# A change to a kernel

A Trainium2 kernel in Tile for eight cores. Each change is traced through the code before it is run; then its result is given, and at the end why.

## The inputs

From the reference program:

~~~python
D_MODEL = 1024
BATCH = 1
SEQ = 2048
DEPTH = 1
DEC_BATCH = 1
DEC_SEQ = 1024
PAST_LEN = 128
CONV_WIDTH = 512
CONV_KERNEL = 31
N_HEADS = 4
HEAD_DIM = 64
V_DIM = 2 * HEAD_DIM
ATTN_WIDTH = N_HEADS * V_DIM
QK_WIDTH = N_HEADS * 2 * HEAD_DIM
ROPE_THETA = 10000.0
Q_BLOCK = 128
ALPHA = (2.0 * DEPTH) ** 0.25
BETA = (8.0 * DEPTH) ** -0.25
LN_EPS = 1e-5
SPLIT_SIZES = (CONV_WIDTH, CONV_WIDTH, CONV_WIDTH,
               QK_WIDTH, QK_WIDTH, ATTN_WIDTH,
               ATTN_WIDTH,
               D_MODEL, D_MODEL)
IN_WIDTH = sum(SPLIT_SIZES)
SPLIT_POINTS = tuple(int(v) for v in np.cumsum(SPLIT_SIZES)[:-1])
kernel_name = "hybrid_conformer_diffattn_encoder"
_first_inputs = setup_float32
_narrow_inputs = setup_float32
~~~

The reference program's inputs, by name, type and shape, before any split over the cores:

~~~text
x_prompt: bfloat16 [1, 2048, 1024]
x_sample: bfloat16 [1, 1024, 1024]
w_in: bfloat16 [1, 1024, 5632]
b_in: bfloat16 [1, 5632]
conv_dw: bfloat16 [1, 31, 512]
conv_dw_b: bfloat16 [1, 512]
conv_ln_g: bfloat16 [1, 512]
conv_ln_b: bfloat16 [1, 512]
w_conv_proj: bfloat16 [1, 512, 1024]
b_conv_proj: bfloat16 [1, 1024]
lam_q1: bfloat16 [1, 64]
lam_k1: bfloat16 [1, 64]
lam_q2: bfloat16 [1, 64]
lam_k2: bfloat16 [1, 64]
subln_g: bfloat16 [1, 128]
w_attn_o: bfloat16 [1, 512, 1024]
w_out: bfloat16 [1, 1024, 1024]
b_out: bfloat16 [1, 1024]
ln_g: bfloat16 [1, 1024]
ln_b: bfloat16 [1, 1024]
~~~

## The kernel

This version passes the check below. Parts that the changes do not touch are left out, as marked.

~~~python
import ml_dtypes
import numpy as np
import concourse.bass as bass
from concourse import mybir
from concourse.libnrt import PhysicalAddress, get_dma_mask_from_physical
from concourse.libnrt_rust import logical_to_physical_core_id
BF = mybir.dt.bfloat16
F32 = mybir.dt.float32
I32 = mybir.dt.int32
AF = mybir.ActivationFunctionType
ALU = mybir.AluOpType
X = mybir.AxisListType.X
NC = 8
SEQ, DSEQ, D = 2048, 1024, 1024
SP, SS = SEQ // NC, DSEQ // NC
T = SP + SS
HALO = 15
TH = T + 4 * HALO
TAPS = 31
CW = SP + 2 * HALO + SS + 2 * HALO
CN = CW - 2 * HALO
ALPHA = 2.0 ** 0.25
LAM_INIT = 0.2
EPS = 1e-5
OSC = 2.0 ** -20
OCLAMP = 3.0e19 * OSC
SSQ_MAX = 3.4028234663852886e38 * OSC * OSC
GROUPS = [list(range(8))]
C_GA, C_GB, C_CG, C_Q, C_K, C_V, C_AG, C_MC, C_MA = 0, 512, 1024, 1536, 2048, 2560, 3072, 3584, 4608
B_DWB, B_LNG, B_LNB, B_CP, B_SUB = 44, 48, 52, 56, 64
KS = 4 * SS
V1 = 4 * 129
VP = 2 * V1 + 4
ARMS = 512
SAFE = 64.0 * 60.0 * 60.0
def input_shard_spec():
    return {}
def _tables():
    bf = ml_dtypes.bfloat16
    inv = 1.0 / np.power(10000.0, np.arange(0, 64, 2, dtype=np.float32) / 64.0)
    inv128 = np.tile(inv, 4)
# ... lines 42 to 66 left out
def kernel(tc, ins, outs):
# ... lines 68 to 71 left out
    pid = nc.sync.partition_id()
    w_in = ins["w_in"][0]
    import contextlib
    with contextlib.ExitStack() as st:
        st.enter_context(tc.manual_schedule())
        def sbp(name, bufs=1):
            return st.enter_context(tc.sbuf_pool(name=name, bufs=bufs))
        cp = sbp("cp")
        wp = sbp("wp", 4)
        ep = sbp("ep", 4)
        tp = sbp("tp", 2)
        sp_ = sbp("small", 4)
        pg = st.enter_context(tc.psum_pool(name="pg", bufs=2))
        pss = st.enter_context(tc.psum_pool(name="pss", bufs=2))
        pso = st.enter_context(tc.psum_pool(name="pso", bufs=2))
        mode = [0, "gosgos"]
        def gt(dt=F32, n=512):
            k = mode[1][mode[0] % len(mode[1])]
            mode[0] += 1
            if k == "o":
                return pso.tile([128, n], dt, name="o")
            if k == "s":
                w = pss.tile([128, 2 * n], dt, name="s")
                return w[:, 0:n]
            return pg.tile([128, n], dt, name="g")
        xp, xs = ins["x_prompt"][0], ins["x_sample"][0]
        cst = cp.tile([128, 4, 128], BF, name="cst")
        nc.scalar.dma_start(out=cst[:], in_=cst_d[:])
        ident, perm, bones, omean = cst[:, 0, :], cst[:, 1, :], cst[:, 2, :], cst[:, 3, :]
        def wload(c0, q=None, parts=1):
            t = wp.tile([128, 8, 512], BF, name="w")
            src = w_in[:, c0:c0 + 512].rearrange("(a p) f -> p a f", p=128)
            n = 512 // parts
            for i in range(parts):
                (q or nc.sync).dma_start(out=t[:, :, i * n:(i + 1) * n], in_=src[:, :, i * n:(i + 1) * n])
            return t
        w_gb = wp.tile([128, 8, 512], BF, name="w")
        gsrc = w_in[:, C_GB:C_GB + 512].rearrange("(a p) f -> p a f", p=128)
        xn = cp.tile([128, 3, D], BF, name="xn")
        xh = ep.tile([128, D], BF, name="e")
# ... lines 112 to 121 left out
        brow = cp.tile([128, 128], BF, name="brow")
        nc.vector.memset(brow[:], 0.0)
        def rowload(r0, ap, n):
            nc.gpsimd.dma_start(out=brow[r0:r0 + n, :], in_=ap.rearrange("(n p) -> n p", p=128))
# ... lines 126 to 131 left out
        cdw = cp.tile([TAPS, 512], BF, name="cdw")
        nc.gpsimd.dma_start(out=cdw[:], in_=ins["conv_dw"][0])
        w_ga = wload(C_GA)
        tab = cp.tile([128, 2 * T + 64], BF, name="tab")
# ... lines 136 to 139 left out
        bcst = cp.tile([128, 512 + 3 * D], BF, name="bcst")
        nc.sync.dma_start(out=bcst[:, 0:512], in_=ins["b_in"][0, C_V:C_V + 512].partition_broadcast(128))
        lamv = cp.tile([128, 4, 64], BF, name="lamv")
        for i, n in enumerate(("lam_q1", "lam_k1", "lam_q2", "lam_k2")):
            nc.sync.dma_start(out=lamv[:, i, :], in_=ins[n][0].partition_broadcast(128))
        xT = cp.tile([128, 8, TH], BF, name="xT")
# ... lines 146 to 154 left out
        bT = cp.tile([128, 128], F32, name="bT")
        ps = gt(BF, 1024)
        nc.tensor.transpose(ps[:, 0:128], brow[:], ident)
        nc.vector.tensor_copy(bT[:], ps[:, 0:128])
        bTh = cp.tile([128, 128], F32, name="bTh")
        nc.vector.tensor_scalar(bTh[:], in0=bT[:], scalar1=0.5, scalar2=None, op0=ALU.mult)
        cw = cp.tile([128, 4, 32], F32, name="cw")
        ps = gt(BF, 1024)
# ... lines 163 to 165 left out
        agsc = cp.tile([128, 1], F32, name="agsc")
        nc.vector.tensor_scalar(agsc[:], in0=bT[:, B_SUB:B_SUB + 1], scalar1=0.5 * (1.0 - LAM_INIT), scalar2=None, op0=ALU.mult)
        agb = cp.tile([128, 4], F32, name="agb")
        nc.vector.tensor_scalar(agb[:], in0=bT[:, C_AG // 128:C_AG // 128 + 4], scalar1=agsc[:], scalar2=None, op0=ALU.mult)
        cgb = cp.tile([128, 4], F32, name="cgb")
        nc.vector.tensor_scalar(cgb[:], in0=bT[:, C_CG // 128:C_CG // 128 + 4], scalar1=0.25, scalar2=None, op0=ALU.mult)
        mhalf = cp.tile([128, 1], F32, name="mhalf")
        nc.gpsimd.memset(mhalf[:], -0.5)
        def lam_setup():
            lp = sp_.tile([128, 2, 64], F32, name="lp", bufs=1)
            nc.vector.tensor_tensor(lp[:, 0, :], lamv[:, 0, :], lamv[:, 1, :], op=ALU.mult)
            nc.vector.tensor_tensor(lp[:, 1, :], lamv[:, 2, :], lamv[:, 3, :], op=ALU.mult)
            ls = sp_.tile([128, 2], F32, name="ls")
            nc.vector.tensor_reduce(ls[:], in_=lp[:], axis=X, op=ALU.add)
            le = sp_.tile([128, 2], F32, name="le")
            nc.scalar.activation(out=le[:], in_=ls[:], func=AF.Exp)
            nlam = cp.tile([128, 2], F32, name="nlam")
# ... lines 183 to 186 left out
        def proj(wt, j, n):
            ps = gt()
            for k in range(8):
                nc.tensor.matmul(ps[:, 0:n], lhsT=wt[:, k, j * 128:(j + 1) * 128], rhs=xT[:, k, 0:n], start=k == 0, stop=k == 7)
            return ps
        def bcol(c0, j):
            return c0 // 128 + j
        u = cp.tile([128, 4, CW], BF, name="u")
        uh = cp.tile([128, 4, 60], BF, name="uh")
        def glu(a):
            ps = proj(w_gb, a, TH)
            tb = tp.tile([128, 512], F32, name="tb")
# ... lines 199 to 201 left out
            av = tp.tile([128, 512], F32, name="av")
# ... lines 203 to 209 left out
        accs = [tp.tile([128, CN], F32, name=f"acc{a}", bufs=1) for a in range(4)]
        def taps(eng, a, n=TAPS):
            acc = accs[a]
            for j in range(n):
                if j == 0:
                    eng.tensor_scalar(acc[:], in0=u[:, a, 0:CN], scalar1=cw[:, a, 0:1], scalar2=bT[:, B_DWB + a:B_DWB + a + 1], op0=ALU.mult, op1=ALU.add)
                else:
                    eng.scalar_tensor_tensor(acc[:], in0=u[:, a, j:j + CN], scalar=cw[:, a, j:j + 1], in1=acc[:], op0=ALU.mult, op1=ALU.add)
                yield
        vq = []
        def run(q, n):
            while n and q:
                g = q.pop(0)
                try:
                    next(g)
                    q.append(g)
                    n -= 1
                except StopIteration:
                    pass
        def vec(n):
            run(vq, n)
        payk = cp.tile([128, 4 * SP], BF, name="payk")
        payv = cp.tile([128, VP], BF, name="payv")
        pays = cp.tile([128, KS + V1], BF, name="pays")
        qT = cp.tile([128, 4, T], BF, name="qT")
        qst = cp.tile([128, 4], F32, name="qst")
        kP = cp.tile([128, NC, 4 * SP], BF, name="kP")
        vP = cp.tile([128, NC, VP], BF, name="vP")
        kvS = cp.tile([128, NC, KS + V1], BF, name="kvS")
# ... lines 239 to 242 left out
        def rope(wt, c0, h, dst, stat, eng):
            ps = proj(wt, h, T)
            kb = tp.tile([128, CN], BF, name="kb")
            i = bcol(c0, h)
            nc.scalar.activation(out=kb[:, 0:T], in_=ps[:, 0:T], func=AF.Identity, bias=bT[:, i:i + 1])
            t1 = tp.tile([128, CN], BF, name="t1")
# ... lines 249 to 252 left out
            t2 = tp.tile([128, CN], BF, name="t2")
# ... lines 254 to 257 left out
            sq = tp.tile([128, CN], BF, name="sq")
# ... lines 259 to 265 left out
        def vproj(t):
            ps = gt()
            for k in range(8):
                nc.tensor.matmul(ps[:], lhsT=xT[:, k, t * 128:(t + 1) * 128], rhs=w_v[:, k, :], start=k == 0, stop=k == 7)
            dst = pv3[:, t, :, 0:128] if t < 2 else ps3[:, :, 0:128]
            nc.vector.tensor_tensor(dst, ps[:].rearrange("p (h e) -> p h e", h=4), bcst[:, 0:512].rearrange("p (h e) -> p h e", h=4), op=ALU.add)
        kst = cp.tile([128, 4], F32, name="kst")
        b_out, ln_g, ln_b = (bcst[:, 512 + i * D:512 + (i + 1) * D] for i in range(3))
        nc.gpsimd.dma_start(out=b_out, in_=ins["b_out"][0].partition_broadcast(128))
        for a in range(4):
            glu(a)
            if a == 0:
                nc.vector.tensor_scalar(b_out, in0=b_out, scalar1=1.0 / ALPHA, scalar2=None, op0=ALU.mult)
                for t in range(3):
                    nc.gpsimd.tensor_tensor(xn[:, t, :], xn[:, t, :], b_out, op=ALU.add)
            else:
                vq.append(taps(nc.vector, a, TAPS))
                vec(4 if a < 3 else 2)
        w_q = wload(C_Q)
        w_cg = wload(C_CG)
# ... lines 286 to 293 left out
        with tc.collective(replica_groups=GROUPS, shared_outs=[kP[:], vP[:], kvS[:]], sems=3) as cc:
            incs = []
            def bcast(n, o, i):
                incs.append(cc.remote_dma_broadcast_einops(o[:], i[:], remote_sem=cc.sems[n], repeat="R p f -> S p R f"))
# ... lines 298 to 316 left out
            for n, o in enumerate((kP, vP, kvS)):
                cc.wait_inc(cc.sems[n], incs[n], acquire=[o[:]])
        for i, n in ((1, "ln_g"), (2, "ln_b")):
            nc.gpsimd.dma_start(out=bcst[:, 512 + i * D:512 + (i + 1) * D], in_=ins[n][0].partition_broadcast(128))
        dgs = {}
        def conv_diag(a):
            cwb = sp_.tile([128, TAPS, 1], BF, name="cwb", bufs=2)
            nc.vector.tensor_copy(cwb[:, :, 0], cw[:, a, 0:TAPS])
            dg = wp.tile([128, 4096], BF, name="w")
            dgs[a] = dg[:, 0:TAPS * 128].rearrange("p (j q) -> p j q", j=TAPS)
            nc.gpsimd.tensor_tensor(dgs[a], ident.unsqueeze(1).to_broadcast([128, TAPS, 128]), cwb[:].to_broadcast([128, TAPS, 128]), op=ALU.mult)
        def conv_pe(a):
            ps = gt()
            for j in range(TAPS):
                nc.tensor.matmul(ps[:, 0:CN], lhsT=dgs[a][:, j, :], rhs=u[:, a, j:j + CN], start=j == 0, stop=j == TAPS - 1)
            nc.scalar.activation(out=accs[a][:], in_=ps[:, 0:CN], func=AF.Identity, bias=bT[:, B_DWB + a:B_DWB + a + 1])
# ... lines 333 to 340 left out
        cg = cp.tile([128, 4, T], BF, name="cg")
        ag = cp.tile([128, 4, T], BF, name="ag")
        def gate(wt, c0, j, dst, hscale, hbias):
            ps = proj(wt, j, T)
            t = tp.tile([128, 512], F32, name="tb")
            i = bcol(c0, j)
            nc.scalar.activation(out=t[:, 0:T], in_=ps[:, 0:T], func=AF.Tanh, scale=0.5, bias=bTh[:, i:i + 1])
            hh = tp.tile([128, 512], F32, name="av")
            nc.scalar.activation(out=hh[:, 0:T], in_=ps[:, 0:T], func=AF.Identity, scale=hscale, bias=hbias)
            nc.vector.scalar_tensor_tensor(dst, in0=t[:, 0:T], scalar=1.0, in1=hh[:, 0:T], op0=ALU.add, op1=ALU.mult)
        sig = cp.tile([128, 16, T], BF, name="sig")
        oc = cp.tile([128, 3, 4, 128], F32, name="oc")
        ss = cp.tile([128, 3, 4], F32, name="ss")
        slow = cp.tile([128, 3, 4, 128], BF, name="slow")
        nc.gpsimd.memset(slow[:], 0.0)
        flagf = cp.tile([128, 1], F32, name="flagf")
        flk = []
        flagt = cp.tile([1, 1], I32, name="flagt")
        oT = cp.tile([128, 4, T], BF, name="oT")
        ones = cp.tile([1, 128], BF, name="ones")
        nc.gpsimd.memset(ones[:], 1.0)
        kP4 = kP[:].rearrange("p r (h t) -> p r h t", h=4)
        kS4 = kvS[:, :, 0:KS].rearrange("p r (h t) -> p r h t", h=4)
        vP5 = vP[:, :, 0:2 * V1].rearrange("p r (t h e) -> p r t h e", t=2, h=4)
        vS5 = kvS[:, :, KS:KS + V1].rearrange("p r (t h e) -> p r t h e", t=1, h=4)
        kmb = sp_.tile([128, 1], BF, name="kmb")
        def flag1():
            km = sp_.tile([128, 4], F32, name="km")
            nc.vector.tensor_reduce(km[:], in_=vP[:, :, 2 * V1:VP].rearrange("p r h -> p h r"), axis=X, op=ALU.max)
            nc.vector.tensor_tensor(km[:], km[:], qst[:], op=ALU.mult)
            km1 = sp_.tile([128, 1], F32, name="km1")
            nc.vector.tensor_reduce(km1[:], in_=km[:], axis=X, op=ALU.max)
            nc.vector.tensor_scalar(kmb[:], in0=km1[:], scalar1=1.02, scalar2=None, op0=ALU.mult)
        def flag2():
            psf = gt(BF, 1024)
            nc.tensor.transpose(psf[0:1, 0:128], kmb[:], ident)
            kmx = sp_.tile([1, 1], BF, name="kmx")
            nc.vector.tensor_reduce(kmx[:], in_=psf[0:1, 0:128], axis=X, op=ALU.max)
            nc.vector.tensor_scalar(flagt[:], in0=kmx[:], scalar1=SAFE, scalar2=None, op0=ALU.is_lt)
            flk.append(kmx)
        def flag3():
            psb = gt()
            nc.tensor.matmul(psb[:, 0:1], lhsT=ones[:], rhs=flk[0][:], start=True, stop=True)
            nc.vector.tensor_scalar(flagf[:], in0=psb[:, 0:1], scalar1=SAFE, scalar2=None, op0=ALU.is_lt)
        def geom(prompt):
            nq = SP if prompt else SS
            k4, v5 = (kP4, vP5) if prompt else (kS4, vS5)
            return nq, 0 if prompt else SP, k4, v5, nq // 128, 512 // nq
        def evac(o, eng):
            oe = tp.tile([128, 258], F32, name="oe")
            (nc.scalar.copy if eng else nc.vector.tensor_copy)(oe[:], o[:, 0:258])
            return oe
        def normalize(oe, t, h):
            o2 = oe[:].rearrange("p (c e) -> p c e", c=2)
            r = sp_.tile([128, 2], F32, name="r")
            nc.vector.reciprocal(r[:].rearrange("p (c o) -> p c o", o=1), o2[:, :, 128:129])
            nc.vector.tensor_tensor(r[:], r[:], nlam[:], op=ALU.mult)
            tmp = sp_.tile([128, 128], F32, name="otmp", bufs=2)
            nc.vector.tensor_scalar(tmp[:], in0=o2[:, 1, 0:128], scalar1=r[:, 1:2], scalar2=None, op0=ALU.mult)
            nc.vector.scalar_tensor_tensor(oc[:, t, h, :], in0=o2[:, 0, 0:128], scalar=r[:, 0:1], in1=tmp[:], op0=ALU.mult, op1=ALU.add)
            nc.vector.tensor_scalar(oc[:, t, h, :], in0=oc[:, t, h, :], scalar1=OCLAMP, scalar2=-OCLAMP, op0=ALU.min, op1=ALU.max)
        def fin_sq(t0, t1, h):
            for t in range(t0, t1):
                sq = sp_.tile([128, 128], F32, name="osq", bufs=2)
                nc.scalar.activation(out=sq[:], in_=oc[:, t, h, :], func=AF.Square, accum_out=ss[:, t, h:h + 1])
        fins = {}
        def fin_stat(t0, t1, h):
            n = t1 - t0
            fin = sp_.tile([128, 2], F32, name="fin")
            rr = sp_.tile([128, 2], F32, name="rr")
            nc.vector.tensor_scalar(fin[:, 0:n], in0=ss[:, t0:t1, h], scalar1=SSQ_MAX, scalar2=None, op0=ALU.is_le)
            nc.vector.tensor_scalar(rr[:, 0:n], in0=ss[:, t0:t1, h], scalar1=1.0 / 128.0, scalar2=EPS * OSC * OSC, op0=ALU.mult, op1=ALU.add)
            nc.gpsimd.tensor_tensor(rr[:, 0:n], rr[:, 0:n], mhalf[:].to_broadcast([128, n]), op=ALU.pow)
            fins[0] = (fin, rr)
        def fin_on(t0, t1, h, fast=True):
            fin, rr = fins[0]
            n = t1 - t0
            if fast:
                nc.vector.scalar_tensor_tensor(rr[:, 0:n], in0=rr[:, 0:n], scalar=flagf[:], in1=fin[:, 0:n], op0=ALU.mult, op1=ALU.mult)
                on = tp.tile([128, 2, 128], BF, name="on")
            else:
                nc.vector.tensor_tensor(rr[:, 0:n], rr[:, 0:n], fin[:, 0:n], op=ALU.mult)
                on = slow[:, t0:t1, h, :]
            for t in range(t0, t1):
                nc.gpsimd.tensor_scalar(on[:, t - t0, :], in0=oc[:, t, h, :], scalar1=rr[:, t - t0:t - t0 + 1], scalar2=None, op0=ALU.mult)
            fins[1] = on
        def fin_tr(t0, t1, h):
            on = fins[1]
            ps = gt()
            for t in range(t0, t1):
                o = ps[:, (t - t0) * 128:(t - t0 + 1) * 128]
                nc.tensor.matmul(o, lhsT=on[:, t - t0, :], rhs=ident, start=True, stop=False)
                nc.tensor.matmul(o, lhsT=slow[:, t, h, :], rhs=ident, start=False, stop=True)
            c = slice(t0 * 128, t1 * 128)
            nc.vector.tensor_tensor(oT[:, h, c], ps[:, 0:(t1 - t0) * 128], ag[:, h, c], op=ALU.mult)
        def fallback():
            flag = nc.values_load(flagt[0:1, 0:1], min_val=0, max_val=1)
            with tc.If(flag == 0):
                for prompt in (False, True):
# ... lines 440 to 443 left out
                    for h in range(4):
                        for qt in range(nqt):
                            o = pso.tile([128, 512], F32, name="o")
                            for c in range(2):
                                ch = slice(c * 64, c * 64 + 64)
                                lq = qT[ch, h, q0 + qt * 128:q0 + (qt + 1) * 128]
                                mx = sp_.tile([128, 4], F32, name="mx")
                                def scores(g):
                                    s = pg.tile([128, 512], F32, name="g")
                                    nc.tensor.matmul(s[:].rearrange("p (r t) -> p r t", r=nr), lhsT=lq, rhs=k4[ch, g * nr:(g + 1) * nr, h, :], start=True, stop=True)
                                    return s
# ... lines 455 to 457 left out
                                nm = sp_.tile([128, 1], F32, name="nm")
                                nc.vector.tensor_reduce(nm[:], in_=mx[:, 0:ng], axis=X, op=ALU.max)
                                nc.vector.tensor_scalar(nm[:], in0=nm[:], scalar1=-0.125, scalar2=None, op0=ALU.mult)
                                for g in range(ng):
                                    s = scores(g)
                                    e = ep.tile([128, 2, 512], BF, name="e")
                                    nc.scalar.activation(out=e[:, 0, :], in_=s[:], func=AF.Exp, scale=0.125, bias=nm[:])
                                    pt = pg.tile([128, 1024], BF, name="g")
# ... lines 466 to 468 left out
                                    for b in range(4):
                                        r, tt = g * nr + b // nqt, b % nqt
                                        nc.tensor.matmul(o[:, c * 129:(c + 1) * 129], lhsT=e[:, 1, b * 128:(b + 1) * 128], rhs=v5[:, r, tt, h, :], start=c == 0 and g == 0 and b == 0, stop=c == 1 and g == ng - 1 and b == 3, skip_group_check=True)
                            normalize(evac(o, 0), t0 + qt, h)
                        fin_sq(t0, t0 + nqt, h)
                        fin_stat(t0, t0 + nqt, h)
                        fin_on(t0, t0 + nqt, h, fast=False)
        conv_diag(0)
        wms = [wload(C_MC)]
# ... lines 478 to 508 left out
        qz = cp.tile([128, 4, T], BF, name="qz")
        nc.vector.tensor_scalar(qz[:], in0=qT[:], scalar1=flagf[:], scalar2=None, op0=ALU.mult)
        fallback()
        mode[1] = "g"
        mps = [None]
        def mgate_half(i):
            g = i // 2
            if i % 2 == 0:
                mps[0] = gt()
            ps = mps[0]
            for k in range(4 * (i % 2), 4 * (i % 2) + 4):
                nc.tensor.matmul(ps[:, 0:T], lhsT=wms[g // 4][:, k, (g % 4) * 128:(g % 4 + 1) * 128], rhs=xT[:, k, 0:T], start=k == 0, stop=k == 7)
            if i % 2 == 1:
                t = tp.tile([128, 512], F32, name="tb")
                c = bcol(C_MC, g)
                nc.scalar.activation(out=t[:, 0:T], in_=ps[:, 0:T], func=AF.Tanh, scale=0.5, bias=bTh[:, c:c + 1])
                nc.gpsimd.tensor_scalar(sig[:, g, :], in0=t[:, 0:T], scalar1=0.5, scalar2=0.5, op0=ALU.mult, op1=ALU.add)
        uf = u[:, :, 0:T]
        ln = {}
        def ln_copy():
            ln["cb"] = []
            for a in range(4):
                cb = tp.tile([128, CN], BF, name="t2" if a % 2 else "sq")
                nc.gpsimd.tensor_copy(cb[:], accs[a][:])
                ln["cb"].append(cb)
        def ln_mean():
            psm = gt()
            for a in range(4):
                nc.tensor.matmul(psm[:, 0:CN], lhsT=omean, rhs=ln["cb"][a][:], start=a == 0, stop=a == 3)
            mean = tp.tile([128, CN], F32, name="mean", bufs=1)
            nc.vector.tensor_copy(mean[:], psm[:, 0:CN])
            ln["mean"] = mean
            ln["sq"] = []
        def ln_sub(a):
            nc.vector.tensor_tensor(accs[a][:], accs[a][:], ln["mean"][:], op=ALU.subtract)
        def ln_sq(a):
            if True:
                sq = tp.tile([128, CN], BF, name="kb" if a % 2 else "t1")
                if a % 2:
                    nc.scalar.activation(out=sq[:], in_=accs[a][:], func=AF.Square)
                else:
                    nc.gpsimd.tensor_tensor(sq[:], accs[a][:], accs[a][:], op=ALU.mult)
                ln["sq"].append(sq)
        def ln_var():
            psv = gt()
            for s, o in enumerate((0, 128, SP + 30)):
                for a in range(4):
                    nc.tensor.matmul(psv[:, s:s + 1], lhsT=ln["sq"][a][:, o:o + 128], rhs=omean[:, 0:1], start=a == 0, stop=a == 3)
            rv = sp_.tile([128, 3], F32, name="rv")
            nc.vector.tensor_scalar(rv[:], in0=psv[:, 0:3], scalar1=EPS, scalar2=None, op0=ALU.add)
            nc.gpsimd.tensor_tensor(rv[:], rv[:], mhalf[:].to_broadcast([128, 3]), op=ALU.pow)
            ln["rv"] = rv
        def ln_diag():
            rv = ln["rv"]
            nc.vector.tensor_scalar(rv[:], in0=rv[:], scalar1=512.0, scalar2=None, op0=ALU.mult)
            ln["dr"] = []
            for s in range(3):
                dr = tp.tile([128, 128], BF, name="dr", bufs=3)
                nc.vector.tensor_scalar(dr[:], in0=ident, scalar1=rv[:, s:s + 1], scalar2=None, op0=ALU.mult)
                ln["dr"].append(dr)
        def ln_rstd():
            psr = gt()
            for s in range(3):
                nc.tensor.matmul(psr[:, s * 128:(s + 1) * 128], lhsT=omean, rhs=ln["dr"][s][:], start=True, stop=True)
            rst = tp.tile([128, T], BF, name="rst", bufs=1)
            nc.vector.tensor_copy(rst[:], psr[:, 0:T])
            ln["rst"] = rst
        def ln_hat(a):
            rst = ln["rst"]
            gcol, bc = bT[:, B_LNG + a:B_LNG + a + 1], bT[:, B_LNB + a:B_LNB + a + 1]
            xhat = tp.tile([128, T], BF, name="xhat")
            nc.vector.tensor_tensor(xhat[:, 0:SP], accs[a][:, 0:SP], rst[:, 0:SP], op=ALU.mult)
            nc.vector.tensor_tensor(xhat[:, SP:T], accs[a][:, SP + 30:CN], rst[:, SP:T], op=ALU.mult)
            hl = tp.tile([128, T], BF, name="hl", bufs=4)
            nc.vector.tensor_scalar(hl[:], in0=xhat[:], scalar1=gcol, scalar2=bc, op0=ALU.mult, op1=ALU.add)
            ln["hl", a] = hl
        def ln_tanh(a):
            hl = ln["hl", a]
            t = tp.tile([128, 512], F32, name="av")
            nc.scalar.activation(out=t[:, 0:T], in_=hl[:], func=AF.Tanh, scale=0.5)
            nc.vector.scalar_tensor_tensor(hl[:], in0=t[:, 0:T], scalar=1.0, in1=hl[:], op0=ALU.add, op1=ALU.mult)
            nc.vector.tensor_tensor(uf[:, a, :], hl[:], cg[:, a, :], op=ALU.mult)
        mc = sig[:, 0:8, :]
        wl = {}
        def load_cp():
            wl["cp"] = wp.tile([128, 4, D], BF, name="w")
            nc.sync.dma_start(out=wl["cp"][:], in_=ins["w_conv_proj"][0].rearrange("(a p) f -> p a f", p=128))
        def load_ao():
            wl["ao"] = wp.tile([128, 4, D], BF, name="w")
            nc.sync.dma_start(out=wl["ao"][:], in_=ins["w_attn_o"][0].rearrange("(a p) f -> p a f", p=128))
        def load_o(hf):
            wl[hf] = wp.tile([128, 8, 512], BF, name="w")
            nc.sync.dma_start(out=wl[hf][:], in_=ins["w_out"][0][:, hf * 512:(hf + 1) * 512].rearrange("(a p) f -> p a f", p=128))
        def yconv(d):
            ps = gt()
            for k in range(4):
                nc.tensor.matmul(ps[:, 0:T], lhsT=wl["cp"][:, k, d * 128:(d + 1) * 128], rhs=uf[:, k, :], start=k == 0, stop=k == 3)
            nc.vector.scalar_tensor_tensor(mc[:, d, :], in0=ps[:, 0:T], scalar=bT[:, B_CP + d:B_CP + d + 1], in1=sig[:, d, :], op0=ALU.add, op1=ALU.mult)
        mg = cp.tile([128, 8, T], BF, name="mg")
        def yattn_mm(d, c0, n):
            c = slice(c0, c0 + n)
            ps = gt()
            for k in range(4):
                nc.tensor.matmul(ps[:, 0:n], lhsT=wl["ao"][:, k, d * 128:(d + 1) * 128], rhs=oT[:, k, c], start=k == 0, stop=k == 3)
            ya = tp.tile([128, SP], BF, name="ya")
            nc.vector.tensor_tensor(ya[:, 0:n], ps[:, 0:n], sig[:, 8 + d, c], op=ALU.mult)
            return ya
        def yattn_add(ya, d, c0, n):
            c = slice(c0, c0 + n)
            nc.vector.tensor_tensor(mg[:, d, c], ya[:, 0:n], mc[:, d, c], op=ALU.add)
        def yattn(ds, c0, n):
            prev = None
            for d in ds:
                cur = yattn_mm(d, c0, n)
                if prev is not None:
                    yattn_add(prev, d - 1, c0, n)
                prev = cur
            yattn_add(prev, ds[-1], c0, n)
        epst = cp.tile([128, 1], F32, name="epst")
        nc.gpsimd.memset(epst[:], EPS)
        def out_mm(t):
            z = [tp.tile([128, 512], F32, name=n) for n in ("tb", "av")]
            bs = sp_.tile([128, 2, 6], F32, name="bs")
            for hf in range(2):
                ps = gt()
                for k in range(8):
                    nc.tensor.matmul(ps[:], lhsT=mg[:, k, t * 128:(t + 1) * 128], rhs=wl[hf][:, k, :], start=k == 0, stop=k == 7)
                nc.vector.scalar_tensor_tensor(z[hf][:], in0=xn[:, t, hf * 512:(hf + 1) * 512], scalar=ALPHA, in1=ps[:], op0=ALU.mult, op1=ALU.add)
                nc.vector.bn_stats(out=bs[:, hf, :], in_=z[hf][:])
            mv = sp_.tile([128, 2], F32, name="mv")
            nc.vector.bn_aggr(out=mv[:], in_=bs[:])
            rs = sp_.tile([128, 2], F32, name="rs")
            nc.scalar.activation(out=rs[:, 0:1], in_=mv[:, 1:2], func=AF.Sqrt, bias=epst[:])
            nc.vector.reciprocal(rs[:, 0:1], rs[:, 0:1])
            nc.vector.tensor_scalar(rs[:, 1:2], in0=mv[:, 0:1], scalar1=rs[:, 0:1], scalar2=-1.0, op0=ALU.mult, op1=ALU.mult)
            ob = ep.tile([128, D], BF, name="e")
            for hf in range(2):
                s = slice(hf * 512, (hf + 1) * 512)
                nc.scalar.activation(out=ob[:, s], in_=z[hf][:], func=AF.Identity, scale=rs[:, 0:1], bias=rs[:, 1:2])
            return ob
        def out_ln(ob):
            for a, b in ((0, 512), (512, 1024)):
                nc.vector.tensor_tensor(ob[:, a:b], ob[:, a:b], ln_g[:, a:b], op=ALU.mult)
            for a, b in ((0, 512), (512, 1024)):
                nc.vector.tensor_tensor(ob[:, a:b], ob[:, a:b], ln_b[:, a:b], op=ALU.add)
        gas = [x[:, :, 0:D] for x in (kP, vP, kvS)]
        def send(cc, obs):
            for arm in tc.SwitchCoreId([mybir.EngineType.Pool], n=ARMS):
                rank = arm.logical % NC
                chip = [logical_to_physical_core_id(arm.logical - rank + r, arm.node_id_4) for r in range(NC)]
                to = PhysicalAddress.from_phys(chip[0], node_id=arm.node_id_4)
                masks = [get_dma_mask_from_physical(p, chip[0]) for p in chip]
                for t, ob in obs:
                    cc.remote_dma(gas[t][:, rank, :], ob[:], remote_sem=cc.sems[t], pid=to.pnc, routing_id=to.rid, dma_engine_mask=masks[rank])
                if rank == 0:
                    for t, ob in obs:
                        cc.wait_inc(cc.sems[t], sum(m.bit_count() for m in masks), acquire=[gas[t]])
            for t, ob in obs:
                if t < 2:
                    dst = outs[0][0].rearrange("(r i p) f -> i p r f", r=NC, i=2)[t]
                else:
                    dst = outs[1][0].rearrange("(r p) f -> p r f", r=NC)
                nc.sync.dma_start(out=dst, in_=gas[t])
        later = {}
        def at(n, f, *a):
            later.setdefault(n, []).append((f, a))
        seq = [(False, h, g, 2) for h in range(4) for g in range(2)] + [(True, h, g, 8) for h in range(4) for g in range(8)]
        halves = [n for n, (p, h, g, ng) in enumerate(seq) if not p or g < 6]
        at(9, load_cp)
        at(17, load_ao)
        at(25, load_o, 0)
        at(33, load_o, 1)
        L0 = 24
        def conv_end():
            vec(200)
        at(L0, conv_end)
        at(L0, ln_copy)
        at(L0 + 2, ln_mean)
        for a in range(4):
            at(L0 + 2 + a // 2, ln_sub, a)
            at(L0 + 4 + a // 2, ln_sq, a)
        at(L0 + 6, ln_var)
        at(L0 + 8, ln_diag)
        at(L0 + 10, ln_rstd)
        for a in range(4):
            at(L0 + 11 + a, ln_hat, a)
            at(L0 + 12 + a, ln_tanh, a)
        def qk(n):
            prompt, h, g, ng = seq[n]
            nq, q0, k4, v5, nqt, per = geom(prompt)
            s = pss.tile([128, 2, per, nq], F32, name="s")
            for i in range(per):
                r, tt = divmod(g * per + i, nqt)
                for c in range(2):
                    nc.tensor.matmul(s[:, c, i, :], lhsT=k4[c * 64:c * 64 + 64, r, h, tt * 128:(tt + 1) * 128], rhs=qz[c * 64:c * 64 + 64, h, q0:q0 + nq], start=True, stop=True)
            e = ep.tile([128, 2, per, nq], BF, name="e")
            nc.scalar.activation(out=e[:], in_=s[:], func=AF.Exp, scale=0.125)
            return e
        os = {}
        def pv(n, e, now):
            prompt, h, g, ng = seq[n]
            nq, q0, k4, v5, nqt, per = geom(prompt)
            if g == 0:
                os[0] = [pso.tile([128, 512], F32, name="o") for _ in range(nqt)]
            for i in range(per):
                r, tt = divmod(g * per + i, nqt)
                for qt in range(nqt):
                    for c in range(2):
                        nc.tensor.matmul(os[0][qt][:, c * 129:(c + 1) * 129], lhsT=e[:, c, i, qt * 128:(qt + 1) * 128], rhs=v5[:, r, tt, h, :], start=g == 0 and i == 0 and c == 0, stop=g == ng - 1 and i == per - 1 and c == 1, skip_group_check=True)
            if g == ng - 1:
                t0 = 0 if prompt else 2
                oes = [evac(os[0][qt], qt) for qt in range(nqt)]
                for qt in range(nqt):
                    normalize(oes[qt], t0 + qt, h)
                for i, f in enumerate((fin_sq, fin_stat, fin_on, fin_tr)):
                    at(now + 1 + i + i // 3, f, t0, t0 + nqt, h)
        def events(n):
            for f, a in later.pop(n, []):
                f(*a)
        for n in range(0, len(seq), 2):
            e0 = qk(n)
            e1 = qk(n + 1)
            for i in (n, n + 1):
                if i in halves:
                    mgate_half(halves.index(i))
            events(n)
            pv(n, e0, n + 1)
            vec(2)
            events(n + 1)
            pv(n + 1, e1, n + 1)
            vec(2 if seq[n + 1][2] < seq[n + 1][3] - 2 else 3)
        n = len(seq) - 1
        mode[1] = "gs"
        for d in range(8):
            yconv(d)
            events(n + 1 + d)
        assert not later, later
        mode[1] = "gosgos"
        yattn(range(8), SP, SS)
        ob = out_mm(2)
        with tc.collective(replica_groups=GROUPS, shared_outs=gas, sems=3) as cc:
            yattn(range(0, 4), 0, SP)
            out_ln(ob)
            send(cc, [(2, ob)])
            yattn(range(4, 8), 0, SP)
            obs = []
            for t in range(2):
                ob = out_mm(t)
                out_ln(ob)
                obs.append((t, ob))
            send(cc, obs)
~~~

## The check

Each version is built for the chip and then run in the instruction-level simulator with its race detector on. The run must end, and the outputs must be finite and agree with the reference within bounds. A version can fail by a data race, a semaphore race, a deadlock, NaN or inf, wrong values, a read of memory that it has not written, or a refusal by the build. The simulator fills memory that was never written with NaN and refuses most reads of bytes that still belong to an earlier tile. Tile gives a tile its slot at its first write; tiles of one tag take their slots in the order in which the code first writes them, while other ready work may be reordered; a deadlock over slots is found when the kernel is built.

## Change 1, to the kernel above

~~~diff
--- before.py
+++ after.py
@@ -216,6 +216,20 @@
                 else:
                     eng.scalar_tensor_tensor(acc[:], in0=u[:, a, j:j + CN], scalar=cw[:, a, j:j + 1], in1=acc[:], op0=ALU.mult, op1=ALU.add)
                 yield
+        NPT = 14
+        accp = tp.tile([128, CN], F32, name="accp", bufs=1)
+        def pool_taps():
+            for j in range(TAPS - NPT, TAPS):
+                if j == TAPS - NPT:
+                    nc.gpsimd.tensor_scalar(accp[:], in0=u[:, 1, j:j + CN], scalar1=cw[:, 1, j:j + 1], scalar2=None, op0=ALU.mult)
+                else:
+                    pr = tp.tile([128, CN], F32, name="pr", bufs=1)
+                    nc.gpsimd.tensor_scalar(pr[:], in0=u[:, 1, j:j + CN], scalar1=cw[:, 1, j:j + 1], scalar2=None, op0=ALU.mult)
+                    nc.gpsimd.tensor_tensor(accp[:], accp[:], pr[:], op=ALU.add)
+                yield
+        pq = [pool_taps()]
+        def poolv(n):
+            run(pq, n)
         vq = []
         def run(q, n):
             while n and q:
@@ -279,7 +293,7 @@
                 for t in range(3):
                     nc.gpsimd.tensor_tensor(xn[:, t, :], xn[:, t, :], b_out, op=ALU.add)
             else:
-                vq.append(taps(nc.vector, a, TAPS))
+                vq.append(taps(nc.vector, a, TAPS - NPT if a == 1 else TAPS))
                 vec(4 if a < 3 else 2)
         w_q = wload(C_Q)
         w_cg = wload(C_CG)
@@ -386,12 +400,8 @@
             nq = SP if prompt else SS
             k4, v5 = (kP4, vP5) if prompt else (kS4, vS5)
             return nq, 0 if prompt else SP, k4, v5, nq // 128, 512 // nq
-        def evac(o, eng):
-            oe = tp.tile([128, 258], F32, name="oe")
-            (nc.scalar.copy if eng else nc.vector.tensor_copy)(oe[:], o[:, 0:258])
-            return oe
         def normalize(oe, t, h):
-            o2 = oe[:].rearrange("p (c e) -> p c e", c=2)
+            o2 = oe[:, 0:258].rearrange("p (c e) -> p c e", c=2)
             r = sp_.tile([128, 2], F32, name="r")
             nc.vector.reciprocal(r[:].rearrange("p (c o) -> p c o", o=1), o2[:, :, 128:129])
             nc.vector.tensor_tensor(r[:], r[:], nlam[:], op=ALU.mult)
@@ -469,11 +479,12 @@
                                     for b in range(4):
                                         r, tt = g * nr + b // nqt, b % nqt
                                         nc.tensor.matmul(o[:, c * 129:(c + 1) * 129], lhsT=e[:, 1, b * 128:(b + 1) * 128], rhs=v5[:, r, tt, h, :], start=c == 0 and g == 0 and b == 0, stop=c == 1 and g == ng - 1 and b == 3, skip_group_check=True)
-                            normalize(evac(o, 0), t0 + qt, h)
+                            normalize(o, t0 + qt, h)
                         fin_sq(t0, t0 + nqt, h)
                         fin_stat(t0, t0 + nqt, h)
                         fin_on(t0, t0 + nqt, h, fast=False)
         conv_diag(0)
+        poolv(1)
         wms = [wload(C_MC)]
         for j in range(4):
             gate(w_cg, C_CG, j, cg[:, j, :], 0.25, cgb[:, j:j + 1])
@@ -605,155 +616,196 @@
                 nc.tensor.matmul(ps[:, 0:T], lhsT=wl["cp"][:, k, d * 128:(d + 1) * 128], rhs=uf[:, k, :], start=k == 0, stop=k == 3)
             nc.vector.scalar_tensor_tensor(mc[:, d, :], in0=ps[:, 0:T], scalar=bT[:, B_CP + d:B_CP + d + 1], in1=sig[:, d, :], op0=ALU.add, op1=ALU.mult)
         mg = cp.tile([128, 8, T], BF, name="mg")
-        def yattn_mm(d, c0, n):
-            c = slice(c0, c0 + n)
-            ps = gt()
-            for k in range(4):
-                nc.tensor.matmul(ps[:, 0:n], lhsT=wl["ao"][:, k, d * 128:(d + 1) * 128], rhs=oT[:, k, c], start=k == 0, stop=k == 3)
-            ya = tp.tile([128, SP], BF, name="ya")
-            nc.vector.tensor_tensor(ya[:, 0:n], ps[:, 0:n], sig[:, 8 + d, c], op=ALU.mult)
-            return ya
-        def yattn_add(ya, d, c0, n):
-            c = slice(c0, c0 + n)
-            nc.vector.tensor_tensor(mg[:, d, c], ya[:, 0:n], mc[:, d, c], op=ALU.add)
-        def yattn(ds, c0, n):
-            prev = None
-            for d in ds:
-                cur = yattn_mm(d, c0, n)
-                if prev is not None:
-                    yattn_add(prev, d - 1, c0, n)
-                prev = cur
-            yattn_add(prev, ds[-1], c0, n)
+        yps = {}
+        def yattn_mm(t, b, k0=0, k1=4):
+            if k0 == 0:
+                yps[t, b] = gt()
+            ps = yps[t, b]
+            for i in range(4):
+                d = 4 * b + i
+                for k in range(k0, k1):
+                    nc.tensor.matmul(ps[:, i * 128:(i + 1) * 128], lhsT=wl["ao"][:, k, d * 128:(d + 1) * 128], rhs=oT[:, k, t * 128:(t + 1) * 128], start=k == 0 and i == 0, stop=k == 3 and i == 3, skip_group_check=True)
+        def yattn_out(t, b):
+            c, r = slice(t * 128, (t + 1) * 128), slice(4 * b, 4 * b + 4)
+            ya = tp.tile([128, 4, 128], BF, name="ya")
+            nc.vector.tensor_tensor(ya[:], yps[t, b][:].rearrange("p (d q) -> p d q", d=4), sig[:, 8 + 4 * b:12 + 4 * b, c], op=ALU.mult)
+            nc.vector.tensor_tensor(mg[:, r, c], ya[:], mc[:, r, c], op=ALU.add)
+        def yattn(t, b):
+            yattn_mm(t, b)
+            yattn_out(t, b)
         epst = cp.tile([128, 1], F32, name="epst")
         nc.gpsimd.memset(epst[:], EPS)
-        def out_mm(t):
-            z = [tp.tile([128, 512], F32, name=n) for n in ("tb", "av")]
-            bs = sp_.tile([128, 2, 6], F32, name="bs")
-            for hf in range(2):
-                ps = gt()
-                for k in range(8):
-                    nc.tensor.matmul(ps[:], lhsT=mg[:, k, t * 128:(t + 1) * 128], rhs=wl[hf][:, k, :], start=k == 0, stop=k == 7)
-                nc.vector.scalar_tensor_tensor(z[hf][:], in0=xn[:, t, hf * 512:(hf + 1) * 512], scalar=ALPHA, in1=ps[:], op0=ALU.mult, op1=ALU.add)
-                nc.vector.bn_stats(out=bs[:, hf, :], in_=z[hf][:])
+        zt = {}
+        def out_mm(t, q):
+            hf = q // 2
+            if q == 0:
+                zt[t] = [[tp.tile([128, 512], F32, name=n) for n in ("tb", "av")], sp_.tile([128, 2, 6], F32, name="bs"), None]
+            if q % 2 == 0:
+                zt[t][2] = gt()
+            for k in range(4 * (q % 2), 4 * (q % 2) + 4):
+                nc.tensor.matmul(zt[t][2][:], lhsT=mg[:, k, t * 128:(t + 1) * 128], rhs=wl[hf][:, k, :], start=k == 0, stop=k == 7)
+        def out_z(t, hf):
+            z, bs, ps = zt[t]
+            nc.vector.scalar_tensor_tensor(z[hf][:], in0=xn[:, t, hf * 512:(hf + 1) * 512], scalar=ALPHA, in1=ps[:], op0=ALU.mult, op1=ALU.add)
+            nc.vector.bn_stats(out=bs[:, hf, :], in_=z[hf][:])
+        def out_stat(t):
             mv = sp_.tile([128, 2], F32, name="mv")
-            nc.vector.bn_aggr(out=mv[:], in_=bs[:])
+            nc.vector.bn_aggr(out=mv[:], in_=zt[t][1][:])
             rs = sp_.tile([128, 2], F32, name="rs")
-            nc.scalar.activation(out=rs[:, 0:1], in_=mv[:, 1:2], func=AF.Sqrt, bias=epst[:])
-            nc.vector.reciprocal(rs[:, 0:1], rs[:, 0:1])
-            nc.vector.tensor_scalar(rs[:, 1:2], in0=mv[:, 0:1], scalar1=rs[:, 0:1], scalar2=-1.0, op0=ALU.mult, op1=ALU.mult)
-            ob = ep.tile([128, D], BF, name="e")
-            for hf in range(2):
-                s = slice(hf * 512, (hf + 1) * 512)
-                nc.scalar.activation(out=ob[:, s], in_=z[hf][:], func=AF.Identity, scale=rs[:, 0:1], bias=rs[:, 1:2])
-            return ob
-        def out_ln(ob):
-            for a, b in ((0, 512), (512, 1024)):
-                nc.vector.tensor_tensor(ob[:, a:b], ob[:, a:b], ln_g[:, a:b], op=ALU.mult)
-            for a, b in ((0, 512), (512, 1024)):
-                nc.vector.tensor_tensor(ob[:, a:b], ob[:, a:b], ln_b[:, a:b], op=ALU.add)
-        gas = [x[:, :, 0:D] for x in (kP, vP, kvS)]
-        def send(cc, obs):
+            nc.vector.tensor_scalar(rs[:, 1:2], in0=mv[:, 1:2], scalar1=EPS, scalar2=None, op0=ALU.add)
+            nc.gpsimd.tensor_tensor(rs[:, 0:1], rs[:, 1:2], mhalf[:], op=ALU.pow)
+            zt[t] += [mv, rs]
+        halfs = (slice(0, 512), slice(512, 1024))
+        def out_ln(t):
+            z, bs, ps, mv, rs = zt[t]
+            ob = xn[:, t, :]
+            nb = sp_.tile([128, 1], F32, name="nb")
+            nc.vector.tensor_scalar(nb[:], in0=mv[:, 0:1], scalar1=rs[:, 0:1], scalar2=-1.0, op0=ALU.mult, op1=ALU.mult)
+            for hf, s in enumerate(halfs):
+                nc.scalar.activation(out=ob[:, s], in_=z[hf][:], func=AF.Identity, scale=rs[:, 0:1], bias=nb[:])
+            for s in halfs:
+                nc.gpsimd.tensor_tensor(ob[:, s], ob[:, s], ln_g[:, s], op=ALU.mult)
+                nc.gpsimd.tensor_tensor(ob[:, s], ob[:, s], ln_b[:, s], op=ALU.add)
+        def out_ln_dve(t):
+            z, bs, ps, mv, rs = zt[t]
+            ob = xn[:, t, :]
+            for hf, s in enumerate(halfs):
+                nc.vector.scalar_tensor_tensor(z[hf][:], in0=z[hf][:], scalar=mv[:, 0:1], in1=ln_g[:, s], op0=ALU.subtract, op1=ALU.mult)
+            for hf, s in enumerate(halfs):
+                nc.vector.scalar_tensor_tensor(ob[:, s], in0=z[hf][:], scalar=rs[:, 0:1], in1=ln_b[:, s], op0=ALU.mult, op1=ALU.add)
+        g2 = nc.dram_tensor("gather_s", [NC, 128, D], BF)
+        g0 = nc.dram_tensor("gather_p0", [NC, 128, D], BF)
+        gS, gP0 = g2[:, :, :], g0[:, :, :]
+        gP1 = kvS[:, :, 0:D]
+        out_p = outs[0][0].rearrange("(r i p) f -> i r p f", r=NC, i=2)
+        out_s = outs[1][0].rearrange("(r p) f -> r p f", r=NC)
+        pieces = {
+            2: [(0, xn[:, 2, :], lambda r: gS[r], gS, out_s)],
+            0: [(1, xn[:, 0, :], lambda r: gP0[r], gP0, out_p[0])],
+            1: [(2 + i, xn[i * 64:i * 64 + 64, 1, :], (lambda r, i=i: gP1[i * 64:i * 64 + 64, r, :]), gP1[i * 64:i * 64 + 64],
+                 out_p[1][:, i * 64:i * 64 + 64, :].rearrange("r p f -> p r f")) for i in range(2)],
+        }
+        def send(t):
+            cc = ccs[0]
             for arm in tc.SwitchCoreId([mybir.EngineType.Pool], n=ARMS):
                 rank = arm.logical % NC
                 chip = [logical_to_physical_core_id(arm.logical - rank + r, arm.node_id_4) for r in range(NC)]
                 to = PhysicalAddress.from_phys(chip[0], node_id=arm.node_id_4)
                 masks = [get_dma_mask_from_physical(p, chip[0]) for p in chip]
-                for t, ob in obs:
-                    cc.remote_dma(gas[t][:, rank, :], ob[:], remote_sem=cc.sems[t], pid=to.pnc, routing_id=to.rid, dma_engine_mask=masks[rank])
+                for n, ob, dst, buf, o in pieces[t]:
+                    cc.remote_dma(dst(rank), ob, remote_sem=cc.sems[n], pid=to.pnc, routing_id=to.rid, dma_engine_mask=masks[rank])
                 if rank == 0:
-                    for t, ob in obs:
-                        cc.wait_inc(cc.sems[t], sum(m.bit_count() for m in masks), acquire=[gas[t]])
-            for t, ob in obs:
-                if t < 2:
-                    dst = outs[0][0].rearrange("(r i p) f -> i p r f", r=NC, i=2)[t]
-                else:
-                    dst = outs[1][0].rearrange("(r p) f -> p r f", r=NC)
-                nc.sync.dma_start(out=dst, in_=gas[t])
+                    for n, ob, dst, buf, o in pieces[t]:
+                        cc.wait_inc(cc.sems[n], sum(m.bit_count() for m in masks), acquire=[buf])
+            for n, ob, dst, buf, o in pieces[t]:
+                nc.sync.dma_start(out=o, in_=buf)
         later = {}
         def at(n, f, *a):
             later.setdefault(n, []).append((f, a))
-        seq = [(False, h, g, 2) for h in range(4) for g in range(2)] + [(True, h, g, 8) for h in range(4) for g in range(8)]
-        halves = [n for n, (p, h, g, ng) in enumerate(seq) if not p or g < 6]
-        at(9, load_cp)
-        at(17, load_ao)
-        at(25, load_o, 0)
-        at(33, load_o, 1)
-        L0 = 24
+        seq = [(2, h, g) for h in range(4) for g in range(2)] + [(t, h, g) for t in range(2) for h in range(4) for g in range(4)]
+        NG = {0: 4, 1: 4, 2: 2}
+        M1 = 26
+        for i in range(32):
+            at(i * M1 // 32, mgate_half, i)
+        at(M1 * 10 // 32, load_cp)
+        at(M1 * 18 // 32, load_ao)
+        at(M1 * 26 // 32, load_o, 0)
+        at(M1, load_o, 1)
+        for g in (gS, gP0):
+            at(2, nc.sync.dma_start, g.rearrange("r p f -> p r f"), kP[:, :, 0:D])
+        fill = [(yconv, d) for d in range(8)]
+        for t in (2, 0):
+            fill += [(yattn, t, 0), (yattn, t, 1)]
+            fill += [(out_mm, t, 0), (out_mm, t, 1), (out_mm, t, 2), (out_mm, t, 3)]
+        L0 = 15
         def conv_end():
             vec(200)
+            poolv(200)
+            nc.vector.tensor_tensor(accs[1][:], accs[1][:], accp[:], op=ALU.add)
         at(L0, conv_end)
         at(L0, ln_copy)
-        at(L0 + 2, ln_mean)
+        at(L0 + 1, ln_mean)
         for a in range(4):
-            at(L0 + 2 + a // 2, ln_sub, a)
-            at(L0 + 4 + a // 2, ln_sq, a)
-        at(L0 + 6, ln_var)
-        at(L0 + 8, ln_diag)
-        at(L0 + 10, ln_rstd)
+            at(L0 + 1 + a // 2, ln_sub, a)
+            at(L0 + 2 + a // 2, ln_sq, a)
+        at(L0 + 4, ln_var)
+        at(L0 + 5, ln_diag)
+        at(L0 + 6, ln_rstd)
         for a in range(4):
-            at(L0 + 11 + a, ln_hat, a)
-            at(L0 + 12 + a, ln_tanh, a)
+            at(L0 + 7 + a, ln_hat, a)
+            at(L0 + 8 + a, ln_tanh, a)
+        F0 = L0 + 12
+        for i, (f, *a) in enumerate(fill):
+            n = F0 + i * (40 - F0) // len(fill)
+            at(n, f, *a)
+            if f is out_mm:
+                t, q = a
+                if q % 2:
+                    at(n, out_z, t, q // 2)
+                if q == 3:
+                    at(n, out_stat, t)
+                    at(n + 1, out_ln, t)
+                    at(n + 1, send, t)
         def qk(n):
-            prompt, h, g, ng = seq[n]
-            nq, q0, k4, v5, nqt, per = geom(prompt)
-            s = pss.tile([128, 2, per, nq], F32, name="s")
-            for i in range(per):
-                r, tt = divmod(g * per + i, nqt)
+            t, h, g = seq[n]
+            s = pss.tile([128, 2, 4, 128], F32, name="s")
+            for i in range(4):
+                r, tt = (g * 4 + i, 0) if t == 2 else divmod(g * 4 + i, 2)
                 for c in range(2):
-                    nc.tensor.matmul(s[:, c, i, :], lhsT=k4[c * 64:c * 64 + 64, r, h, tt * 128:(tt + 1) * 128], rhs=qz[c * 64:c * 64 + 64, h, q0:q0 + nq], start=True, stop=True)
-            e = ep.tile([128, 2, per, nq], BF, name="e")
+                    k4 = kS4 if t == 2 else kP4
+                    nc.tensor.matmul(s[:, c, i, :], lhsT=k4[c * 64:c * 64 + 64, r, h, tt * 128:(tt + 1) * 128], rhs=qz[c * 64:c * 64 + 64, h, t * 128:(t + 1) * 128], start=True, stop=True)
+            e = ep.tile([128, 2, 4, 128], BF, name="e")
             nc.scalar.activation(out=e[:], in_=s[:], func=AF.Exp, scale=0.125)
             return e
         os = {}
-        def pv(n, e, now):
-            prompt, h, g, ng = seq[n]
-            nq, q0, k4, v5, nqt, per = geom(prompt)
+        def pv(n, e):
+            t, h, g = seq[n]
             if g == 0:
-                os[0] = [pso.tile([128, 512], F32, name="o") for _ in range(nqt)]
-            for i in range(per):
-                r, tt = divmod(g * per + i, nqt)
-                for qt in range(nqt):
-                    for c in range(2):
-                        nc.tensor.matmul(os[0][qt][:, c * 129:(c + 1) * 129], lhsT=e[:, c, i, qt * 128:(qt + 1) * 128], rhs=v5[:, r, tt, h, :], start=g == 0 and i == 0 and c == 0, stop=g == ng - 1 and i == per - 1 and c == 1, skip_group_check=True)
-            if g == ng - 1:
-                t0 = 0 if prompt else 2
-                oes = [evac(os[0][qt], qt) for qt in range(nqt)]
-                for qt in range(nqt):
-                    normalize(oes[qt], t0 + qt, h)
-                for i, f in enumerate((fin_sq, fin_stat, fin_on, fin_tr)):
-                    at(now + 1 + i + i // 3, f, t0, t0 + nqt, h)
+                os[0] = pso.tile([128, 512], F32, name="o")
+            for i in range(4):
+                r, tt = (g * 4 + i, 0) if t == 2 else divmod(g * 4 + i, 2)
+                v5 = vS5 if t == 2 else vP5
+                for c in range(2):
+                    nc.tensor.matmul(os[0][:, c * 129:(c + 1) * 129], lhsT=e[:, c, i, :], rhs=v5[:, r, tt, h, :], start=g == 0 and i == 0 and c == 0, stop=g == NG[t] - 1 and i == 3 and c == 1, skip_group_check=True)
+            if g == NG[t] - 1:
+                normalize(os[0], t, h)
+                for f, m in ((fin_sq, 1), (fin_stat, 2), (fin_on, 3), (fin_tr, 5)):
+                    at(n + m, f, t, t + 1, h)
         def events(n):
             for f, a in later.pop(n, []):
                 f(*a)
+        ccs = []
         for n in range(0, len(seq), 2):
+            if n == 12:
+                ccs.append(st.enter_context(tc.collective(replica_groups=GROUPS, shared_outs=[gS, gP0, gP1], sems=4)))
             e0 = qk(n)
             e1 = qk(n + 1)
-            for i in (n, n + 1):
-                if i in halves:
-                    mgate_half(halves.index(i))
             events(n)
-            pv(n, e0, n + 1)
-            vec(2)
+            pv(n, e0)
+            vec(3)
+            poolv(1)
             events(n + 1)
-            pv(n + 1, e1, n + 1)
-            vec(2 if seq[n + 1][2] < seq[n + 1][3] - 2 else 3)
-        n = len(seq) - 1
-        mode[1] = "gs"
-        for d in range(8):
-            yconv(d)
-            events(n + 1 + d)
+            pv(n + 1, e1)
+            vec(3)
+            poolv(1)
+        n = len(seq)
+        mode[1] = "sg"
+        events(n)
+        events(n + 1)
+        yattn_mm(1, 0, 0, 3)
+        events(n + 2)
+        yattn_mm(1, 1, 0, 3)
+        events(n + 3)
+        events(n + 4)
         assert not later, later
-        mode[1] = "gosgos"
-        yattn(range(8), SP, SS)
-        ob = out_mm(2)
-        with tc.collective(replica_groups=GROUPS, shared_outs=gas, sems=3) as cc:
-            yattn(range(0, 4), 0, SP)
-            out_ln(ob)
-            send(cc, [(2, ob)])
-            yattn(range(4, 8), 0, SP)
-            obs = []
-            for t in range(2):
-                ob = out_mm(t)
-                out_ln(ob)
-                obs.append((t, ob))
-            send(cc, obs)
+        for b in range(2):
+            yattn_mm(1, b, 3, 4)
+        for b in range(2):
+            yattn_out(1, b)
+        for q in range(4):
+            out_mm(1, q)
+            if q % 2:
+                out_z(1, q // 2)
+        out_stat(1)
+        out_ln_dve(1)
+        send(1)
~~~

### Trace

1. Hunks, in order.
- Hunk 1: `accp` and `pr` (tags in `tp`, 414 fp32, one buffer each); generator `pool_taps` for j 17..30 of channel block 1; `poolv`.
- Hunk 2: the DVE taps of a == 1 stop after 17.
- Hunk 3: `evac` and tag "oe" go; `normalize` reads its argument's columns 0..257.
- Hunk 4: the fallback passes the PSUM tile `o` directly; `poolv(1)` after `conv_diag(0)`.
- Hunk 5: `yattn`, `out_mm` and the layer-norm tail are split by 128-row tile; the result lands in `xn`. Gathers go to DRAM `gather_s`, `gather_p0` and to `kvS`, on four semaphores. `seq` is 40 steps of (t, h, g). The event schedule, `qk`, `pv` and the tail are rewritten; the collective opens at n == 12.

2. Split convolution. Are taps 17..30 counted once? DVE takes j 0..16 with the bias, Pool j 17..30 without it, 14 trips; the first trip writes `accp` before any trip adds to it. `conv_end` at event 15 drains both queues, then adds `accp` to `accs[1]`, ahead of `ln_copy` in the same list. The first overwrite of `u`, in `ln_tanh`, comes at event 23. The operands are all SBUF, legal for Pool. The sum is complete.

3. SBUF space. New: accp 1656, pr 1656, ya +1024, nb about 128; gone: oe 2064. The growth is about 2400 bytes. The printed tiles sum roughly as: cp 129,700, wp 32,768, ep 8,192, tp before 33,350, small 4,750, so about 208,750 before and 211,150 after. The Trainium skill's SBUF page gives about 208 KiB usable, 212,992. About 1.8 KB remain, less some padding; a tile in the omitted lines could change this. No overflow follows from the printed lines.

4. `normalize` from PSUM. Does any DVE instruction take two PSUM tensors? `reciprocal` and `tensor_scalar` read only `o2`; `scalar_tensor_tensor` has `in1=tmp[:]` in SBUF. One PSUM input each, so the skill's limit on PSUM inputs holds. "o" has two slots, and a head's tile is released by `normalize` before the head after next needs it.

5. Attention indices. t = 2: NG 2, tiles g*4+i = 0..7, r = 0..7. t = 0: g 0..3, `divmod(.,2)` covers 16 tiles. `qz` columns t*128 agree with SP = 256 for t = 2. The start flag falls on g = 0, i = 0, c = 0 only; it clears the whole bank's bits, and the c = 1 columns then overwrite. The first `v5` tile of c = 1 is therefore not lost.

6. Finalisation. Could `fins` be overwritten early? For t = 2 heads end at n = 1, 3, 5, 7. Head 0: stat 3, on 4, tr 6. Head 1 ends at 3: stat 5, on 6. At event 6 `fin_tr` of head 0 was appended by `pv(1)`, before `fin_on` of head 1 by `pv(3)`; it reads `fins[1]` first. `fins[0]` is set at 3, read at 4, reset at 5. For t = 0, 1 heads are four steps apart. The last, n = 39, uses events 40, 41, 42, 44, all run in the tail.

7. PSUM tag "g", two slots, now with `mgate_half` pairs split over events. Trip times i*26//32: pair (2,3) at 1 and 2; pair (8,9) at 6 and 7, with `fin_tr` at 6 in the second slot; pair (20,21) at 16 and 17. Event 16 holds half 20 (slot A, still open), then `ln_mean` (slot B), then `fin_tr` for the head that ended at n = 11. Does the third tile wait for A, whose closing matmuls come later on PE? B is freed by `nc.vector.tensor_copy(mean[:], psm[:, 0:CN])`, which needs nothing later on PE. Slots are taken from a free pool, so `fin_tr` gets B and half 21 closes A. Under strict rotation it would deadlock; with a free pool it does not. This is the riskiest place so far.

8. Remaining "g" openings. Pair (24,25): `ln_var` at 19 takes B, half 25 is first in list 20. Pair (30,31): `fin_tr` at 24, closed at 25. `out_mm(2,0)` at 33 closes at 34 with `out_z`, q 2 opens at 34, closes at 35; `out_mm(0,*)` at 37, 38, 38, 39. `fin_tr` at 32, 36 and 40 meets no open half. In the tail, "sg" alternates, so the two open `yattn_mm(1, b)` tiles take different tags and `fin_tr` at 44 uses the other slot of one.

9. Weight slots "w". `load_cp` at 8 follows half 7 (event 5); `load_ao` at 14 follows half 15 (12); `load_o` 0 at 21 follows half 23 (18); `load_o` 1 at 26 follows half 31 (25). Each reuses a finished slot.

10. Batched `yattn_mm`. Four column blocks share a bank, start only at i = 0, k = 0. Later blocks find clear bits and overwrite, the first idiom the skill gives for groups sharing a bank. In the tail k 0..2 comes after the head 2 transpose at event 40; k = 3 follows event 44 and adds. `oT` of t = 0, head 3, is written at 28, before `yattn(0, b)` at 36.

11. Fill order. `yconv` runs at 27..31, after `ln_tanh` at 26 and the last `sig` write at 25. `yattn(2, b)` at 32, out at 33..35, `out_ln` and `send` at 36; t = 0 sends at 40. `zt[t]` has three items until `out_stat` appends two, matching each unpacking. `out_z` of hf 0 is listed before q = 2 replaces the PSUM tile. "tb" and "av" have no other users after 26. `xn[:, t, :]` is overwritten only after both `out_z` reads.

12. Gather. Who writes `gS` and `gP0` before ranks other than 0 copy them out? The DMA from `kP` at event 2, on every core, with D = 1024 columns. `kvS` holds sample keys and values, last read at n = 7; the collective naming `gP1` opens at 12, so peers' writes follow that release through `shared_outs`. Pieces use semaphores 0, 1, 2, 3, once each; each wait expects the sum over all masks. Rank 0's Pool sends its own piece before it waits, and no peer waits for a piece from rank 0 there. The half pieces are partitions 0..63 and 64..127, matching source and destination. Exit runs before the pools close, being the last context entered.

13. Numbers. The new `rs` is (var + EPS)^-0.5 by Pool `pow`; `out_ln` computes z*rs - mean*rs, then gain and bias; `out_ln_dve` subtracts the mean first, same value. No loss beyond bf16 rounding appears.

14. Weighing. No certain fault was met. The riskiest new access is the third "g" tile at event 16, closed by the copy of `psm` into `mean` freeing its slot; next come the DRAM `shared_outs` and the narrow SBUF margin. The forecast is a pass, with deadlock the likeliest alternative.

Verdict before the run: it passes the check (chance of passing: 69 in 100).

### Result

The version passed the check.

## Why change 1 passed

A near version produced NaN or inf:

~~~text
concourse.bass_interp.WorkerFailure: Worker process crashed during simulation: 8 (exit code 1)
Worker 8 raised bass_rust.NonfiniteError: gather_s has 1048576 nan elements, 100%
~~~

From that version to this one:

~~~diff
--- before.py
+++ after.py
@@ -712,4 +712,6 @@
         at(M1 * 26 // 32, load_o, 0)
         at(M1, load_o, 1)
+        for g in (gS, gP0):
+            at(2, nc.sync.dma_start, g.rearrange("r p f -> p r f"), kP[:, :, 0:D])
         fill = [(yconv, d) for d in range(8)]
         for t in (2, 0):
~~~

The riskiest place is `send`. `wait_inc` stands under `if rank == 0:`, and every remote destination is core 0 (`PhysicalAddress.from_phys(chip[0], ...)`). Yet `nc.sync.dma_start(out=o, in_=buf)` runs after the switch on all eight cores. On ranks 1 to 7 no peer writes the new DRAM tensors `gather_s` and `gather_p0`, so a local write must come first.

It does: at event 2, `g.rearrange("r p f -> p r f")` is filled from `kP[:, :, 0:D]` for both. `kP` is [128, 8, 1024] and already holds the gathered keys, so the fill covers all 8 × 128 × 1024 = 1048576 elements with finite values.

The near version differs only in lacking that loop. Its message gives exactly that count, `gather_s has 1048576 nan elements, 100%`, on worker 8. With every element NaN, no piece had landed there, so worker 8 is likely a rank other than 0. The deciding rule is the checker's: never-written memory is NaN.

`gP1` needed no fill, because it lies in `kvS`, whose 1028 columns were written by the first collective. The old `gas` buffers were likewise written SBUF, which protected the same copies before. On rank 0 the fill comes before the collective opened at n == 12, with `gS` and `gP0` in `shared_outs`; that likely orders peers' writes after it.

The trace in hindsight. The forecast was right. Step 12 decided it: it asked who writes `gS` and `gP0` on ranks other than 0 and closed it with the event 2 DMA. One phrase there is false: "sends its own piece before it waits". `cc.wait_inc` by default executes nothing and holds no engine; later accesses to the acquired buffer wait.

Step 14 ranked the third "g" tile above this place, though the near run shows the DRAM fill was needed. Step 7's "taken from a free pool" was a guess; the pass settles that the build found no slot deadlock. Step 3's margin rested partly on left-out lines, as did step 9's finished slots; the pass settles that both fit.

To carry over. When a gather received on one rank moves from written SBUF tiles into new DRAM tensors, check that every core running the later copy-out has written the whole tensor first, including ranks that receive nothing.
